# A change to a kernel

A Trainium2 kernel in Tile. Each change is traced through the code before it is run; then its result is given, and at the end why.

## The inputs

From the reference program:

~~~python
D_MODEL = 1024
BATCH = 1
SEQ = 512
DEPTH = 1
GRID_W = 64
CTX_LEN = 256
N_HEADS = 8
N_KV_HEADS = 2
HEAD_DIM = 128
ROPE_THETA = 10000.0
Q_BLOCK = 128
CONV_DIM = 512
CONV_WIDTH = 31
FFN_DIM = 2816
FFN_CONV_WIDTH = 3
EPS = 1e-6
Q_DIM = N_HEADS * HEAD_DIM
KV_DIM = N_KV_HEADS * HEAD_DIM
IN_DIM = Q_DIM + 2 * KV_DIM + 2 * CONV_DIM + 2 * D_MODEL
SPLITS = (Q_DIM, Q_DIM + KV_DIM, Q_DIM + 2 * KV_DIM, Q_DIM + 2 * KV_DIM + 2 * CONV_DIM)
kernel_name = 'hybrid_gqa_conformer_convglu_dit_block'
_drawn_inputs = setup_inputs
def setup_inputs(seed: int = 0) -> dict:
    key = jax.random.key(seed)
    ks = jax.random.split(key, 24)
    def nrm(k, shape, scale):
        return jax.random.normal(k, shape, jnp.float32) * scale
    return {
        'x': nrm(ks[0], (BATCH, SEQ, D_MODEL), 1.0),
        'c': nrm(ks[1], (BATCH, D_MODEL), 1.0),
        'ctx': nrm(ks[2], (BATCH, CTX_LEN, D_MODEL), 1.0),
        'c_ctx': nrm(ks[3], (D_MODEL,), 1.0),
        'w_mod': nrm(ks[4], (DEPTH, D_MODEL, 6 * D_MODEL), 0.5 * D_MODEL ** -0.5),
        'b_mod': nrm(ks[5], (DEPTH, 6 * D_MODEL), 0.02),
        'norm1_g': 1.0 + nrm(ks[6], (DEPTH, D_MODEL), 0.02),
        'w_in': nrm(ks[7], (DEPTH, D_MODEL, IN_DIM), D_MODEL ** -0.5),
        'q_norm_g': 1.0 + nrm(ks[8], (DEPTH, HEAD_DIM), 0.02),
        'k_norm_g': 1.0 + nrm(ks[9], (DEPTH, HEAD_DIM), 0.02),
        'w_attn_out': nrm(ks[10], (DEPTH, Q_DIM, D_MODEL), Q_DIM ** -0.5),
        'conv_dw_w': nrm(ks[11], (DEPTH, CONV_WIDTH, CONV_DIM), CONV_WIDTH ** -0.5),
        'conv_dw_b': nrm(ks[12], (DEPTH, CONV_DIM), 0.02),
        'conv_ln_g': 1.0 + nrm(ks[13], (DEPTH, CONV_DIM), 0.02),
        'conv_ln_b': nrm(ks[14], (DEPTH, CONV_DIM), 0.02),
        'w_conv_out': nrm(ks[15], (DEPTH, CONV_DIM, D_MODEL), CONV_DIM ** -0.5),
        'w_out': nrm(ks[16], (DEPTH, D_MODEL, D_MODEL), D_MODEL ** -0.5),
        'norm2_g': 1.0 + nrm(ks[17], (DEPTH, D_MODEL), 0.02),
        'w_up': nrm(ks[18], (DEPTH, D_MODEL, 2 * FFN_DIM), D_MODEL ** -0.5),
        'ffn_dw_w': nrm(ks[19], (DEPTH, FFN_CONV_WIDTH, FFN_DIM), FFN_CONV_WIDTH ** -0.5),
        'ffn_dw_b': nrm(ks[20], (DEPTH, FFN_DIM), 0.02),
        'w_down': nrm(ks[21], (DEPTH, FFN_DIM, D_MODEL), FFN_DIM ** -0.5),
        'final_g': 1.0 + nrm(ks[22], (D_MODEL,), 0.02),
    }
def setup_inputs(seed=0):
    import zlib
    import numpy as np
    out = dict(_drawn_inputs(seed))
    spreads = {}
    factors = {'ctx': 8.0,
     'c_ctx': 3.155,
     'b_mod': 2.851,
     'norm1_g': 8.0,
     'q_norm_g': 8.0,
     'k_norm_g': 8.0,
     'conv_dw_b': 22.758,
     'conv_ln_g': 34.018,
     'conv_ln_b': 35.22,
     'norm2_g': 8.0,
     'ffn_dw_b': 23.725,
     'final_g': 8.132}
    for name, (base, spread) in spreads.items():
        noise = np.random.default_rng([zlib.crc32(name.encode()), seed]).standard_normal(out[name].shape)
        drawn = base * np.exp(spread * noise) if base else spread * noise
        out[name] = __import__('jax').numpy.asarray(drawn.astype(out[name].dtype))
    for name, factor in factors.items():
        out[name] = (out[name] * factor).astype(out[name].dtype)
    return out
~~~

## The kernel

This version passes the check below.

~~~python
from contextlib import ExitStack, contextmanager
import numpy as np
import concourse.bass as bass
import concourse.tile as tile
from concourse import mybir
from concourse.masks import make_identity
F32 = mybir.dt.float32
F32R = mybir.dt.float32r
AF = mybir.ActivationFunctionType
ALU = mybir.AluOpType
AX = mybir.AxisListType
P = 128
D = 1024
KT = D // P
T = 512
TT = T // P
CTX = 256
NH = 8
HD = 128
CONV = 512
CT = CONV // P
TAPS = 31
FFN = 2816
FT = FFN // P
EPS = 1e-6
GRID_W = 64
THETA = 10000.0
CH = 2048
GROUPS = ((0, 11), (11, 7), (18, 4))
CB = 2 * 512 + 32
FIRST = "m0 x0 r0 m1 w0 a0 r1 m2 w1 r2 a1 b0 m3 r3 a2 b1 a3 b2 b3"
WHOLE = (("sh1", 0), ("sc1", 0), ("sc1", 1))
Q_ORDER = "quqqq|uusfufsfsfsf"
KV_LAG, Q_LAG = 3, 3
KV_TAPS = (3, 4, 4, 3, 3, 2, 2, 1, 3, 2, 0, 2, 0, 0, 1, 1, 2, 1, 0, 0)
HEAD_TAPS = (0, 0, 0, 1, 1, 1, 1, 0)
GATE_TAPS = (6, 8, 4)
EARLY, AHEAD = 48, 6
HEAD_FILL = (2, 4, 5, 4, 5, 4, 4, 4)
PV_FIRST = (3, 4, 5)
LN_AT = (3, 4, 6)
MOD_IN = (0, 5, 6, 9, 11, 11)
MOD_OUT = (1, 6, 7, 10, 12, 12)
V_C, V_CC, V_BMOD, V_N1, V_N2 = 0, 8, 16, 64, 72
V_CW, V_CB, V_LG, V_LB = 80, 204, 208, 212
V_FW, V_FB = 216, 282
NV = 304
def cols(w, lo, hi):
    k = w.shape[0] // P
    return w[:, lo:hi].reshape(k, P, hi - lo).transpose(1, 0, 2).reshape(P, -1)
def krows(w, k0, k1, lo, hi):
    return cols(w[k0 * P : k1 * P], lo, hi)
def layout(inp):
    f = lambda n: np.asarray(inp[n])
    w_mod = f("w_mod")[0]
    w_in = f("w_in")[0]
    perm = np.concatenate([np.arange(0, HD, 2), np.arange(1, HD, 2)])
    nqk = (NH + 2) * HD
    qk = w_in[:, :nqk].reshape(D, NH + 2, HD)[:, :, perm].reshape(D, nqk)
    chunks, at = [], {}
    def put(name, a):
        at[name] = len(chunks)
        if a.shape[1] < CH:
            a = np.concatenate([a, np.zeros((P, CH - a.shape[1]), a.dtype)], 1)
        chunks.append(a)
    two = lambda p, q: np.concatenate([p, q], 1)
    w_up, w_dn = f("w_up")[0], f("w_down")[0]
    w_ao, w_co, w_o = f("w_attn_out")[0], f("w_conv_out")[0], f("w_out")[0]
    for j in range(4):
        put(("sc1", j), cols(w_mod, D + 256 * j, D + 256 * j + 256))
        put(("sh1", j), cols(w_mod, 256 * j, 256 * j + 256))
    for name, o in (("g1", 2 * D), ("sh2", 3 * D), ("sc2", 4 * D), ("g2", 5 * D)):
        for j in range(4):
            put((name, j), krows(w_mod, 4 * (j % 2), 4 * (j % 2) + 4, o + 512 * (j // 2), o + 512 * (j // 2) + 512))
    u0, g0 = 1536, 2560
    blk = lambda w, o, i, n=P: cols(w, o + n * i, o + n * i + n)
    for i in range(CT):
        put(("u", i), two(blk(w_in, u0 + CONV, i), blk(w_in, u0, i)))
    kv = np.concatenate([qk[:, D:], w_in[:, 1280:1536]], 1)
    for h in range(2):
        put(("kv", h), krows(kv, 4 * h, 4 * h + 4, 0, 512))
        put(("q0", h), krows(qk, 4 * h, 4 * h + 4, 0, 512))
        put(("q1", h), krows(qk, 4 * h, 4 * h + 4, 512, 1024))
    for j in range(0, 4, 2):
        put(("ga", j // 2), two(blk(w_in, g0, j), blk(w_in, g0, j + 1)))
        put(("ya", j // 2), two(blk(w_ao, 0, j), blk(w_ao, 0, j + 1)))
    for j in range(4, KT):
        put(("gy", j), two(blk(w_in, g0, j), blk(w_ao, 0, j)))
    gb = [blk(w_in, g0 + D, j) for j in range(KT)]
    yb = [blk(w_co, 0, j) for j in range(KT)]
    for j in range(2):
        put(("gz", j), two(gb[2 * j], gb[2 * j + 1]))
    for j in range(4, KT):
        put(("gz", j - 2), two(gb[j], yb[j - 4]))
    for j in range(4, KT, 2):
        put(("gz", 4 + j // 2), two(yb[j], yb[j + 1]))
    for j in range(2):
        for h in range(2):
            put(("wo", j, h), krows(w_o, 4 * h, 4 * h + 4, 512 * j, 512 * j + 512))
    for i in range(FT):
        put(("f", i), two(blk(w_up, 0, i), blk(w_up, FFN, i)))
    for f0, nf in GROUPS:
        for j in range(2):
            for k in range(f0, f0 + nf, 4):
                put(("wd", k, j), krows(w_dn, k, min(k + 4, f0 + nf), 512 * j, 512 * j + 512))
    wts = np.stack(chunks)
    vc = lambda a: a.reshape(-1, P).T
    cw = f("conv_dw_w")[0].reshape(TAPS, CT, P).transpose(2, 1, 0).reshape(P, CT * TAPS)
    fw = f("ffn_dw_w")[0].reshape(3, FT, P).transpose(2, 1, 0).reshape(P, FT * 3)
    vecs = np.concatenate(
        [
            vc(f("c")[0]), vc(f("c_ctx")), vc(f("b_mod")[0]), vc(f("norm1_g")[0]),
            vc(f("norm2_g")[0]), cw, vc(f("conv_dw_b")[0]), vc(f("conv_ln_g")[0]),
            vc(f("conv_ln_b")[0]), fw, vc(f("ffn_dw_b")[0]),
        ],
        1,
    )
    rows = np.concatenate(
        [f("q_norm_g")[0][perm], f("k_norm_g")[0][perm], f("b_mod")[0][2 * D : 3 * D],
         f("b_mod")[0][5 * D :], f("final_g")]
    )[None, :]
    half = HD // 2
    inv = np.float32(THETA) ** (-np.arange(0, half, 2, dtype=np.float32) / np.float32(half))
    r = np.repeat(np.arange(T // GRID_W, dtype=np.float32), GRID_W)
    col = np.tile(np.arange(GRID_W, dtype=np.float32), T // GRID_W)
    ang = np.concatenate([r[:, None] * inv, col[:, None] * inv], -1).astype(np.float32)
    cs = np.stack([np.cos(ang), np.sin(ang)]).astype(np.float32)
    rope = cs.reshape(2, TT, P, half).transpose(2, 0, 1, 3).reshape(P, 2 * TT * half)
    arrays = {
        "x": f("x")[0], "ctx": f("ctx")[0], "wts": wts, "vecs": vecs, "rows": rows,
        "rope": rope,
    }
    return {k: np.ascontiguousarray(v) for k, v in arrays.items()}, at
def body(tc, x_d, ctx_d, wts_d, vecs_d, rows_d, rope_d, out_d, at):
    nc = tc.nc
    es = ExitStack()
    V, S, G, PE = nc.vector, nc.scalar, nc.gpsimd, nc.tensor
    def pool(name, bufs=1, stack=es, **kw):
        return stack.enter_context(tc.tile_pool(name=name, bufs=bufs, reuse_waits="tile", **kw))
    def psum(name, stack):
        return pool(name, 1, stack, space=bass.MemoryType.PSUM)
    hlp = pool("hlp")
    cst = pool("cst")
    wp = pool("wp")
    slot = [cst.tile([P, 2, T], F32R, name=f"s{i}") for i in range(19)]
    cbuf = [cst.tile([P, CB], F32, name=f"cb{i}") for i in range(CT)]
    def split(src, hi, lo):
        a = S.copy(hi, src)
        b = V.tensor_tensor(lo, src, hi.bitcast(F32), ALU.subtract)
        return a.ins, b.ins
    def fetch(name, n=CH):
        raw = wp.tile([P, CH], F32, tag="raw", name="raw", bufs=3)
        nc.sync.dma_start(raw[:, :n], wts_d[at[name], :, :n])
        return raw
    done = []
    def weights(name, w, n=CH):
        raw = fetch(name, n)
        out = []
        for o in range(0, n, 1024):
            m = min(1024, n - o)
            t = hlp.tile([P, 2, 1024], F32R, tag="hl", name="hl", bufs=4)
            done[:] = split(raw[:, o : o + m], t[:, 0, :m], t[:, 1, :m])
            out.append(t[:, :, :m].rearrange("p a (k c) -> p a k c", c=w))
        return out
    def mm3(out, l, r, start, stop):
        l, r = (a if isinstance(a, tuple) else (a[:, 0], a[:, 1]) for a in (l, r))
        PE.matmul(out, lhsT=l[0], rhs=r[0], start=start, stop=False)
        PE.matmul(out, lhsT=l[0], rhs=r[1], start=False, stop=False)
        PE.matmul(out, lhsT=l[1], rhs=r[0], start=False, stop=stop)
    def mm_k(o, w, src, n=KT):
        for k in range(n):
            mm3(o, w[:, :, k], src[k], k == 0, k == n - 1)
    tok = lambda t, n=P: slice(t * P, t * P + n)
    flat = lambda t: t.rearrange("p a b -> p (a b)")
    vecs = cst.tile([P, NV], F32, name="vecs")
    nc.sync.dma_start(vecs, vecs_d)
    ident = cst.tile([P, P], F32, name="ident")
    make_identity(nc, ident)
    ones = cst.tile([P, P], F32, name="ones")
    G.memset(ones, 1.0)
    mhalf = cst.tile([P, 4], F32, name="mhalf")
    G.memset(mhalf, -0.5)
    vcol = lambda o, n=1: vecs[:, o : o + n]
    gq = cst.tile([P, 2, HD], F32, name="gq")
    def rsqrt(dst, ss, n, f=1.0):
        V.tensor_scalar(dst, ss, f / n, f * EPS, ALU.mult, ALU.add)
        G.tensor_tensor(dst, dst, mhalf[:, : dst.shape[1]], ALU.pow)
    cs = cst.tile([P, KT, 2], F32, name="cs")
    th = cst.tile([P, 16], F32, name="th")
    S.activation(th, vcol(V_C, 16), AF.Tanh, scale=0.5)
    V.scalar_tensor_tensor(th, th, 1.0, vcol(V_C, 16), ALU.add, ALU.mult)
    V.tensor_scalar(cs, th.rearrange("p (c k) -> p k c", c=2), 0.5, None, ALU.mult)
    bs = cst.tile([P, 16], F32, name="bs")
    V.tensor_scalar(bs[:, 0:8], vcol(V_BMOD + 8, 8), 1.0, None, ALU.add)
    V.tensor_scalar(bs[:, 8:16], vcol(V_BMOD + 32, 8), 1.0, None, ALU.add)
    cwh = vcol(V_CW, CT * TAPS)
    V.tensor_scalar(cwh, cwh, 0.5, None, ALU.mult)
    A1, B1, A1c, B1c, A2, B2 = (cst.tile([P, 8], F32, name=f"m{i}") for i in range(6))
    def small(n, tag):
        return cst.tile([P, n], F32, tag=tag, name=tag, bufs=4)
    def gemv_steps(part, r, k0, c):
        for k in range(r.shape[1]):
            s = cs[:, k0 + k, c : c + 1]
            if k0 + k == 0:
                yield V.tensor_scalar(part, r[:, k], s, None, ALU.mult)
            else:
                yield V.scalar_tensor_tensor(part, r[:, k], s, part, ALU.mult, ALU.add)
    def gemv(*a):
        for _ in gemv_steps(*a):
            pass
    def new_part():
        return cst.tile([P, 512], F32, tag="part", name="part", bufs=2)
    def to_cols(pt, part, n):
        for h in range(n):
            PE.matmul(pt[:, h : h + 1], lhsT=part[:, tok(h)], rhs=ones[:, 0:1], start=True, stop=True)
    def half_row(name, jj):
        part = new_part()
        for h in range(2):
            raw = fetch((name, 2 * jj + h))
            gemv(part, raw.rearrange("p (k c) -> p k c", c=512), 4 * h, 0)
        return part
    sixths = (("g1", 0), ("g1", 1), ("sc2", 0), ("sc2", 1), ("sh2", 0), ("sh2", 1))
    parts = {}
    def mod2(i):
        parts[i] = half_row(*sixths[i])
    def mod2_steps(i):
        n, jj = sixths[i]
        raw = [fetch((n, 2 * jj + h)) for h in range(2)]
        for _ in range(AHEAD):
            yield None
        parts[i] = new_part()
        for h in range(2):
            yield from gemv_steps(parts[i], raw[h].rearrange("p (k c) -> p k c", c=512), 4 * h, 0)
    def gate_row(pt, dst, part, j, f):
        PE.matmul(pt, lhsT=ones, rhs=part, start=True, stop=True)
        d = dst[:, 512 * j : 512 * j + 512]
        V.tensor_tensor(d, pt, d, ALU.add)
        if f != 1.0:
            V.tensor_scalar(d, d, f, None, ALU.mult)
    def normed(xt, xn, junk):
        ss, rs = small(1, "ss"), small(1, "rs")
        S.activation(junk, xt, AF.Square, accum_out=ss)
        rsqrt(rs, ss, D)
        V.tensor_scalar(xn, xt, rs, None, ALU.mult)
    pP = ExitStack()
    hx = slot[0:8]
    kx = slot[8:10]
    kc = [slot[10][:, :, g * CTX : (g + 1) * CTX] for g in range(2)]
    hc = [slot[11 + k // 2][:, :, (k % 2) * CTX : (k % 2) * CTX + CTX] for k in range(KT)]
    qT = slot[15:19] + slot[11:15]
    vs = [(cst.tile([P, HD], F32R, name=f"va{s}"), cst.tile([P, HD], F32, name=f"vb{s}")) for s in range(6)]
    yp = pool("yp")
    y4 = lambda shape, dt=F32: yp.tile(shape, dt, tag="y", name="y", bufs=2)
    p0s = ExitStack()
    ps = psum("ps0", p0s)
    acc = lambda: ps.tile([P, 512], F32, tag="acc", name="acc", bufs=2)
    trp = lambda: ps.tile([P, 512], F32, tag="tr", name="tr", bufs=2)
    bank = lambda: ps.tile([P, 512], F32, tag="bank", name="bank", bufs=4)
    pA = ExitStack()
    tp = pool("tp", stack=pA)
    tmp = lambda: tp.tile([P, T], F32, tag="tmp", name="tmp", bufs=3)
    TABq = tp.tile([P, 2, TT, HD], F32, tag="tabq", name="tabq", bufs=1)
    mark = [None]
    def heads(a):
        return a.rearrange("p (h c) -> p h c", c=HD)
    def head_scale(src, n, f, rs, junk):
        ss = small(4, "ssq")
        for h in range(n):
            S.activation(junk[:, tok(h)], src[:, tok(h)], AF.Square, accum_out=ss[:, h : h + 1])
        rsqrt(rs, ss[:, :n], HD, f)
    def roped(src, n, t, tab, out, b):
        a, b, src = heads(out), heads(b), heads(src)
        V.tensor_tensor(a[:, :n], src[:, :n], tab[:, 0, t : t + 1, :].broadcast_to([P, n, HD]), ALU.mult)
        V.tensor_tensor(b[:, :n], src[:, :n], tab[:, 1, t : t + 1, :].broadcast_to([P, n, HD]), ALU.mult)
        V.tensor_tensor(a[:, :n, 0:64], a[:, :n, 0:64], b[:, :n, 64:128], ALU.subtract)
        mark[0] = V.tensor_tensor(a[:, :n, 64:128], a[:, :n, 64:128], b[:, :n, 0:64], ALU.add).ins
        return a
    qs = cst.tile([P, 2, TT, 4], F32, name="qs")
    def q_norm(src, c, t, out):
        b = tmp()
        head_scale(src, 4, HD, qs[:, c, t], b)
        return roped(src, 4, t, TABq, out, b)
    def q_put(a, c, t):
        pt = trp()
        for h in range(4):
            PE.transpose(pt[:, tok(h)], a[:, h], ident)
        for h in range(4):
            d = qT[4 * c + h][:, :, tok(t)]
            split(pt[:, tok(h)], d[:, 0], d[:, 1])
    def project(o, wq, src, h, t):
        for k in range(4):
            kk = 4 * h + k
            w = wq[k] if len(wq) == 4 else wq[k // 2][:, :, k % 2]
            mm3(o, src[kk][:, :, tok(t)], w, kk == 0, kk == KT - 1)
    with ExitStack() as p0:
        sp = pool("sp", stack=p0)
        kt = lambda: sp.tile([P, 256], F32, tag="kt", name="kt", bufs=8)
        qt = lambda: sp.tile([P, T], F32, tag="qt", name="qt", bufs=4)
        def kv_norm(src, s):
            rs, qn = small(4, "rsq"), kt()
            head_scale(src, 2, 1.0, rs[:, :2], qn)
            for h in range(2):
                S.activation(qn[:, tok(h)], src[:, tok(h)], AF.Copy, scale=rs[:, h : h + 1])
            split(src[:, 256:384], vs[s][0], vlo[:, s])
            S.copy(vs[s][1], src[:, 384:512])
            if s < TT:
                return roped(qn, 2, s, TABk, kt(), qn)
            qn = heads(qn)
            mark[0] = V.tensor_tensor(qn, qn, gq[:, 1:2, :].broadcast_to([P, 2, HD]), ALU.mult).ins
            return qn
        def kv_put(a, s):
            pt = trp()
            for g in range(2):
                PE.transpose(pt[:, tok(g)], a[:, g], ident)
            for g in range(2):
                d = kx[g][:, :, tok(s)] if s < TT else kc[g][:, :, tok(s - TT)]
                split(pt[:, tok(g)], d[:, 0], d[:, 1])
        xt = [cbuf[t][:, 0:D] for t in range(TT)]
        ct = [y4([P, D]) for t in range(2)]
        def modulated(src, k, a, b, dst, n):
            pt = trp()
            for t in range(n):
                PE.transpose(pt[:, tok(t)], src[t][:, tok(k)], ident)
            w = n * P
            h = tmp()
            S.activation(h[:, :w], pt[:, :w], AF.Identity, bias=b[:, k : k + 1], scale=a[:, k : k + 1])
            return split(h[:, :w], dst[:, 0], dst[:, 1])
        cs4 = sp.tile([P, KT, 32], F32, name="cs4")
        G.memset(cs4, 0.0)
        V.tensor_copy(cs4[:, :, 0:2], cs)
        sel = sp.tile([P, 2], F32, name="sel")
        V.tensor_tensor(sel, ident[:, 0:2], ident[:, 32:34], ALU.add)
        for i in (64, 96):
            V.tensor_tensor(sel, sel, ident[:, i : i + 2], ALU.add)
        def mod_rows(name, j):
            r = fetch((name, j)).rearrange("p (k c) -> p k c", c=256)
            pt = acc()
            if (name, j) in WHOLE:
                n = 2
                for k in range(KT):
                    PE.matmul(pt[0:n, 0:256], lhsT=cs[:, k], rhs=r[:, k], start=k == 0, stop=k == KT - 1)
            else:
                n = P
                for k in range(KT):
                    q = 32 * (k % 4)
                    PE.matmul(
                        pt[q : q + 32, 0:256], lhsT=cs4[:, k], rhs=r[:, k], start=k < 4, stop=k >= 4,
                        tile_position=(0, q),
                    )
            row = sp.tile([n, 256], F32, tag="row", name="row", bufs=2)
            V.tensor_copy(row, pt[0:n, 0:256])
            return row, sel if n == P else ident[0:2, 0:2]
        def to_col2(pt, row):
            for h in range(2):
                PE.matmul(pt[:, 2 * h : 2 * h + 2], lhsT=row[0][:, tok(h)], rhs=row[1], start=True, stop=True)
            return pt[:, 0:4].rearrange("p (h c) -> p c h", c=2)
        ub = [[bank(), bank()], [bank(), bank()]]
        wu = {}
        def mod_x(j):
            s = slice(2 * j, 2 * j + 2)
            pt = acc()
            r1 = mod_rows("sh1", j)
            r2 = mod_rows("sc1", j)
            sc = to_col2(pt[:, 4:8], r2)
            for i, a in enumerate((A1, A1c)):
                V.tensor_tensor(a[:, s], sc[:, i], bs[:, s], ALU.add)
                V.tensor_tensor(a[:, s], a[:, s], vcol(V_N1, 8)[:, s], ALU.mult)
            sh = to_col2(pt[:, 0:4], r1)
            for i, b in enumerate((B1, B1c)):
                V.tensor_tensor(b[:, s], sh[:, i], vcol(V_BMOD, 8)[:, s], ALU.add)
        def rows_x(j):
            for k in (2 * j, 2 * j + 1):
                modulated(xt, k, A1, B1, hx[k], TT)
        def u_mm(j, ks):
            for k in ks:
                for i in range(2):
                    mm3(ub[j][i], wu[j][i][:, :, k], hx[k], k == 0, k == KT - 1)
        after = []
        for op in FIRST.split():
            n = int(op[1])
            if op[0] == "x":
                for t in range(TT):
                    nc.sync.dma_start(xt[t], x_d[tok(t), :])
                for t in range(TT):
                    normed(xt[t], xt[t], flat(slot[8 + t]))
            elif op[0] == "m":
                mod_x(n)
            elif op[0] == "r":
                with ExitStack() as q:
                    for i in after:
                        q.enter_context(tc.issue_after(i))
                    rows_x(n)
            elif op[0] == "w":
                wu[n] = weights(("u", n), P)
                after = list(done)
            else:
                u_mm("ab".index(op[0]), (2 * n, 2 * n + 1))
        cin = [b[:, 0 : T + TAPS - 1] for b in cbuf]
        cacc = [b[:, CB - T : CB] for b in cbuf]
        def glu_b(b):
            tb = tmp()
            S.activation(tb, b, AF.Tanh, scale=0.5)
            return tb
        def glu_a(i, tb, a):
            V.scalar_tensor_tensor(cin[i][:, 15 : 15 + T], tb, 1.0, a, ALU.add, ALU.mult)
            G.memset(cin[i][:, 0:15], 0.0)
            G.memset(cin[i][:, 15 + T :], 0.0)
        for i in range(2):
            glu_a(i, glu_b(ub[i][0]), ub[i][1])
        for t in range(2):
            nc.sync.dma_start(ct[t], ctx_d[tok(t), :])
            normed(ct[t], ct[t], flat(slot[8 + t]))
        TABk = sp.tile([P, 2, TT, HD], F32, name="tabk")
        rp = sp.tile([P, T], F32, name="rp")
        nc.sync.dma_start(gq, rows_d[:, 0:256].partition_broadcast(P))
        nc.sync.dma_start(rp, rope_d)
        rp = rp.rearrange("p (a t c) -> p a t c", a=2, t=TT)
        for i, tab in ((1, TABk), (0, TABq)):
            for ab in range(2):
                for h in range(2):
                    s = slice(h * 64, h * 64 + 64)
                    V.tensor_tensor(tab[:, ab, :, s], rp[:, ab], gq[:, i : i + 1, s].broadcast_to([P, TT, 64]), ALU.mult)
        def conv_taps():
            for i in range(CT):
                for j in range(TAPS):
                    w = cwh[:, i * TAPS + j : i * TAPS + j + 1]
                    if j == 0:
                        yield V.tensor_scalar(cacc[i], cin[i][:, 0:T], w, vcol(V_CB + i), ALU.mult, ALU.add)
                    else:
                        yield V.scalar_tensor_tensor(cacc[i], cin[i][:, j : j + T], w, cacc[i], ALU.mult, ALU.add)
        def conv_steps():
            m = None
            for n, op in enumerate(conv_taps()):
                yield op
                if n + 1 == EARLY:
                    m = mod2_steps(0)
                if m:
                    for op in m:
                        if op is None:
                            break
                        yield op
                    else:
                        m = None
        taps = conv_steps()
        def conv(n):
            with tc.issue_after(mark[0]):
                for _ in range(n):
                    next(taps, None)
        kv_taps = iter(KV_TAPS)
        pk = [bank() for t in range(TT)] + [None, None]
        raw = fetch(("kv", 0))
        for k in range(4):
            split(raw[:, 512 * k : 512 * k + 512], qT[k][:, 0], qT[k][:, 1])
        wk = qT[0:4], weights(("kv", 1), 512)
        for t in range(TT):
            project(pk[t], wk[0], hx, 0, t)
            for k in (2 * t, 2 * t + 1):
                mark[0] = modulated(ct, k, A1c, B1c, hc[k], 2)[1]
            conv(next(kv_taps))
        vlo = y4([P, 8, HD], F32R)
        puts, now = [], [0]
        def put(lag, f, *a):
            puts.append((now[0] + lag, f, a))
        def tick():
            now[0] += 1
            while puts and puts[0][0] <= now[0]:
                _, f, a = puts.pop(0)
                f(*a)
        for t in range(TT):
            project(pk[t], wk[1], hx, 1, t)
            tick()
            put(KV_LAG, kv_put, kv_norm(pk[t], t), t)
            conv(next(kv_taps))
        def conv_u(i):
            w = weights(("u", i), P)
            for g in range(2):
                o = acc()
                for k in range(KT):
                    mm3(o, w[g][:, :, k], hx[k], k == 0, k == KT - 1)
                    if k == 3:
                        yield
                if g == 0:
                    tb = glu_b(o)
                else:
                    glu_a(i, tb, o)
                yield
        pk[4:] = [acc(), acc()]
        wq = weights(("q0", 0), 512)
        for t in range(2):
            project(pk[4 + t], wk[0], hc, 0, t)
            tick()
            conv(next(kv_taps))
        for t in range(2):
            project(pk[4 + t], wk[1], hc, 1, t)
            tick()
            put(KV_LAG, kv_put, kv_norm(pk[4 + t], 4 + t), 4 + t)
            conv(next(kv_taps))
        pq = [bank() for t in range(TT)]
        for t in range(TT):
            if t == 1:
                wq1 = weights(("q0", 1), 512)
            project(pq[t], wq, hx, 0, t)
            tick()
            conv(next(kv_taps))
        u = conv_u(2)
        t = 0
        q_in, q_out = Q_ORDER.split("|")
        for op in q_in:
            if op == "q":
                project(pq[t], wq1, hx, 1, t)
                tick()
                put(Q_LAG, q_put, q_norm(pq[t], 0, t, qt()), 0, t)
                conv(next(kv_taps))
                t += 1
            else:
                next(u)
                tick()
        p0s.close()
        ps = psum("ps1", pP)
        two = lambda: ps.tile([P, 2, 512], F32, tag="sc", name="sc", bufs=2)
    with ExitStack() as p1:
        ap_ = pool("ap_", stack=p1)
        pr = {}
        def scores(h, t):
            sc = flat(two())[:, : T + CTX]
            q = qT[h][:, :, tok(t)]
            mm3(sc[:, 0:T], q, kx[h // 4], True, True)
            mm3(sc[:, T : T + CTX], q, kc[h // 4], True, True)
            mx, sm = small(1, "ss"), small(1, "rs")
            V.tensor_reduce(mx, sc, AX.X, ALU.max, negate=True)
            pt = ap_.tile([P, T + CTX], F32, tag="pr", name="pr", bufs=7)
            r = qs[:, h // 4, t, h % 4 : h % 4 + 1]
            V.tensor_tensor(mx, mx, r, ALU.mult)
            S.activation(pt, sc, AF.Exp, bias=mx, scale=r, accum_out=sm)
            mark[0] = V.reciprocal(sm, sm).ins
            S.activation(pt, pt, AF.Copy, scale=sm)
            pr[h, t] = pt
        def fillers():
            wq = weights(("q1", 0), 512) + weights(("q1", 1), 512)
            qa = {}
            for t in range(TT):
                o = acc()
                for k in range(KT):
                    mm3(o, hx[k][:, :, tok(t)], wq[k // 2][:, :, k % 2], k == 0, k == KT - 1)
                    if k == 3:
                        yield
                    if k == 0 and t:
                        q_put(qa[t - 1], 1, t - 1)
                qa[t] = q_norm(o, 1, t, tmp())
                yield
            yield
            q_put(qa[3], 1, 3)
            yield
            yield from conv_u(3)
            for j in range(2):
                yl.append(y4([P, 2, T]))
                for i, w in enumerate(weights(("ga", j), P)):
                    o = acc()
                    for k in range(KT):
                        mm3(o, w[:, :, k], hx[k], k == 0, k == KT - 1)
                        if k == 3:
                            yield
                    S.activation(yl[j][:, i], o, AF.Tanh, scale=0.5)
                    yield
        yl = []
        fill = fillers()
        pv = {}
        t = 0
        for op in q_out:
            if op == "s":
                while any(f is q_put and a[2] == t for _, f, a in puts):
                    tick()
                scores(0, t)
                t += 1
            else:
                next(u if op == "u" else fill)
                tick()
        assert not puts
        vx = lambda s: kx[0][:, :, tok(s)] if s < TT else kc[0][:, :, tok(s - TT)]
        def values(h, s, pT):
            if s == 0:
                pv[h] = acc()
            v = (vs[s][0], vlo[:, s]) if h < 4 else (vx(s)[:, 0], vx(s)[:, 1])
            mm3(pv[h], v, pT, s == 0, s == 5)
            if s == 5:
                split(pv[h], qT[h][:, 0], qT[h][:, 1])
        last = None
        for h in range(NH):
            for s in range(6):
                pt = trp()
                for t in range(TT):
                    PE.transpose(pt[:, tok(t)], pr[h, t][:, tok(s)], ident)
                if h % 4 == s == 0:
                    plo = tp.tile([P, 2, T], F32R, tag="tabq", name="plo", bufs=1) if h else y4([P, 2, T], F32R)
                pT = ap_.tile([P, T], F32R, tag="pT", name="pT", bufs=3), plo[:, s % 2]
                split(pt, *pT)
                if h == 3:
                    split(vs[s][1], vx(s)[:, 0], vx(s)[:, 1])
                if h in PV_FIRST and last is not None:
                    values(*last)
                if s < TT and h + 1 < NH:
                    scores(h + 1, s)
                if h not in PV_FIRST and last is not None:
                    values(*last)
                last = (h, s, pT)
                conv(HEAD_TAPS[h])
                if s >= HEAD_FILL[h]:
                    next(fill, None)
        values(*last)
        for _ in fill:
            pass
    pA.close()
    pP.close()
    attn = qT
    pE = ExitStack()
    p2 = ExitStack()
    ps = psum("ps2", pE)
    acc = lambda: ps.tile([P, 512], F32, tag="acc", name="acc", bufs=8)
    rows = pool("rows", stack=pE)
    g1b = rows.tile([P, D], F32, name="g1b")
    ex = [rows.tile([P, 2, T], F32R, name="ex")]
    bp = pool("bp", stack=p2)
    tmp = lambda: bp.tile([P, T], F32, tag="tmp", name="tmp", bufs=3)
    ya = [yl[j // 2][:, j % 2] for j in range(4)] + [bp.tile([P, T], F32, name=f"ya{j}") for j in range(4)]
    nc.scalar.dma_start(g1b, rows_d[:, 256 : 256 + D].partition_broadcast(P))
    def branch_a(j, w):
        o = acc()
        mm_k(o, w, attn)
        V.scalar_tensor_tensor(ya[j], ya[j], 1.0, o, ALU.add, ALU.mult)
    def mod2_out(i):
        n, jj = sixths[i]
        if n == "g1":
            return gate_row(acc(), g1b, parts[i], jj, 0.5)
        pt = acc()
        to_cols(pt, parts[i], 4)
        d = slice(4 * jj, 4 * jj + 4)
        if n == "sc2":
            V.tensor_tensor(A2[:, d], pt[:, 0:4], bs[:, 8 + 4 * jj : 12 + 4 * jj], ALU.add)
            V.tensor_tensor(A2[:, d], A2[:, d], vcol(V_N2 + 4 * jj, 4), ALU.mult)
        else:
            V.tensor_tensor(B2[:, d], pt[:, 0:4], vcol(V_BMOD + 24 + 4 * jj, 4), ALU.add)
    def mod2_step(n):
        for i in range(6):
            if MOD_OUT[i] == n:
                mod2_out(i)
        for i in range(1, 6):
            if MOD_IN[i] == n:
                mod2(i)
    def chan_sum(tiles):
        s_ = bp.tile([P, T], F32, tag="ln", name="ln", bufs=2)
        V.tensor_tensor(s_, tiles[0], tiles[1], ALU.add)
        V.tensor_tensor(s_, s_, tiles[2], ALU.add)
        V.tensor_tensor(s_, s_, tiles[3], ALU.add)
        return s_
    co = slot[8:11] + ex
    sq = [c[:, 0:T] for c in cin]
    def ln_mean():
        mu = bp.tile([P, T], F32, tag="ln", name="mu", bufs=2)
        o = acc()
        PE.matmul(o, lhsT=ones, rhs=chan_sum(cacc), start=True, stop=True)
        S.activation(mu, o, AF.Copy, scale=1.0 / CONV)
        for i in range(CT):
            V.tensor_tensor(cacc[i], cacc[i], mu, ALU.subtract)
            S.activation(sq[i], cacc[i], AF.Square)
        return chan_sum(sq)
    def ln_var(s_):
        o = acc()
        to_cols(o, s_, TT)
        rc = small(4, "rsq")
        rsqrt(rc, o[:, 0:TT], CONV)
        for t in range(TT):
            V.tensor_scalar(s_[:, tok(t)], ident, rc[:, t : t + 1], None, ALU.mult)
    def ln_out(s_):
        rs = acc()
        PE.matmul(rs, lhsT=ones, rhs=s_, start=True, stop=True)
        for i in range(CT):
            z, tz = cacc[i], sq[i]
            V.tensor_tensor(z, z, rs, ALU.mult)
            S.activation(z, z, AF.Identity, bias=vcol(V_LB + i), scale=vcol(V_LG + i))
            S.activation(tz, z, AF.Tanh, scale=0.5)
            V.scalar_tensor_tensor(z, tz, 1.0, z, ALU.add, ALU.mult)
            S.activation(co[i][:, 0], z, AF.Copy, scale=0.5)
            V.scalar_tensor_tensor(co[i][:, 1], z, 0.5, co[i][:, 0].bitcast(F32), ALU.mult, ALU.subtract)
    M = hx
    gbs = []
    def gate_b(w):
        o = acc()
        mm_k(o, w, hx)
        gb = bp.tile([P, T], F32, tag="gb", name="gb", bufs=5)
        S.activation(gb, o, AF.Tanh, scale=0.5)
        gbs.append(gb)
    def merged(j, w):
        o = acc()
        mm_k(o, w, co, CT)
        t = tmp()
        V.scalar_tensor_tensor(t, gbs[j], 1.0, o, ALU.add, ALU.mult)
        V.tensor_tensor(ya[j], ya[j], t, ALU.add)
    def gy(j):
        wg, wy = weights(("gy", j), P)
        o = acc()
        mm_k(o, wg, hx)
        S.activation(ya[j], o, AF.Tanh, scale=0.5)
        branch_a(j, wy)
    def steps():
        yield
        for j in range(4, 8):
            gy(j)
            yield
        for j in range(2):
            for i, w in enumerate(weights(("ya", j), P)):
                branch_a(2 * j + i, w)
                yield
        for j in range(2):
            for i, w in enumerate(weights(("gz", j), P)):
                gate_b(w)
                yield
    for n, _ in enumerate(steps()):
        if n < LN_AT[0]:
            for _ in range(GATE_TAPS[n]):
                next(taps, None)
        if n == LN_AT[0]:
            for _ in taps:
                pass
            s_ = ln_mean()
        if n == LN_AT[1]:
            ln_var(s_)
        if n == LN_AT[2]:
            ln_out(s_)
        mod2_step(n)
    for j in range(2, 6):
        wg, wy = weights(("gz", j), P, 1536)
        gate_b(wg)
        merged(j - 2, wy)
    for j in range(6, 8):
        w = weights(("gz", j), P, 1024)[0]
        merged(2 * j - 8, w[:, :, 0:4])
        merged(2 * j - 7, w[:, :, 4:8])
    for j in range(KT):
        split(ya[j], M[j][:, 0], M[j][:, 1])
    p2.close()
    fp = pool("fp", stack=pE)
    tmp = lambda: fp.tile([P, T], F32, tag="tmp", name="tmp", bufs=4)
    g2b, fgb = flat(yl[0]), flat(yl[1])
    extra = [fp.tile([P, 2, T], F32R, name=f"e{i}") for i in range(2)]
    x2 = [b[:, 0:D] for b in cbuf]
    for t in range(TT):
        nc.sync.dma_start(x2[t], x_d[tok(t), :])
    ws = slot[11:19] + slot[8:11] + ex
    wo = {}
    for j, h in ((0, 0), (0, 1), (1, 0)):
        raw = fetch(("wo", j, h))
        for k in range(4):
            wo[j, 4 * h + k] = d = ws.pop(0)
            split(raw[:, 512 * k : 512 * k + 512], d[:, 0], d[:, 1])
    for i, w in enumerate(weights(("wo", 1, 1), 512)):
        wo[1, 4 + 2 * i], wo[1, 5 + 2 * i] = w[:, :, 0], w[:, :, 1]
    hx2 = M
    def out_proj(t, j):
        o = acc()
        for k in range(KT):
            mm3(o, M[k][:, :, tok(t)], wo[j, k], k == 0, k == KT - 1)
        m = tmp()
        d = slice(512 * j, 512 * j + 512)
        V.tensor_tensor(m, o, g1b[:, d], ALU.mult)
        V.tensor_tensor(x2[t][:, d], x2[t][:, d], m, ALU.add)
    def norm2(t):
        xn = fp.tile([P, D], F32, tag="xn", name="xn", bufs=2)
        normed(x2[t], xn, xn)
        return xn
    def norm2_t(t, xn):
        for kk in range(2):
            pt = acc()
            for k in range(4):
                PE.transpose(pt[:, tok(k)], xn[:, tok(4 * kk + k)], ident)
            for k in range(4):
                k_ = 4 * kk + k
                h = tmp()
                S.activation(h[:, :P], pt[:, tok(k)], AF.Identity, bias=B2[:, k_ : k_ + 1], scale=A2[:, k_ : k_ + 1])
                d = hx2[k_][:, :, tok(t)]
                split(h[:, :P], d[:, 0], d[:, 1])
    for t, j in ((0, 0), (1, 0), (0, 1), (1, 1)):
        out_proj(t, j)
    xa = norm2(0), norm2(1)
    out_proj(2, 0)
    norm2_t(0, xa[0])
    out_proj(2, 1)
    norm2_t(1, xa[1])
    xa = norm2(2)
    out_proj(3, 0)
    out_proj(3, 1)
    norm2_t(2, xa)
    xa = norm2(3)
    act_free = slot[8:19] + ex + extra
    act = {}
    ap1s = [fp.tile([P, T + 2], F32, name=f"ap{i}") for i in range(2)]
    for t in ap1s:
        G.memset(t[:, 0:1], 0.0)
        G.memset(t[:, T + 1 : T + 2], 0.0)
    nc.scalar.dma_start(fgb, rows_d[:, 256 + 2 * D :].partition_broadcast(P))
    def up_mm(o, w, lo=0, hi=T):
        for k in range(KT):
            mm3(o[:, lo:hi], w[:, :, k], hx2[k][:, :, lo:hi], k == 0, k == KT - 1)
    def up_out(f, a, b):
        ap1 = ap1s[f % 2]
        S.copy(ap1[:, 1 : T + 1], a)
        fw = lambda j: vcol(V_FW + 3 * f + j)
        cv = tmp()
        V.tensor_scalar(cv, ap1[:, 1 : T + 1], fw(1), vcol(V_FB + f), ALU.mult, ALU.add)
        V.scalar_tensor_tensor(cv, ap1[:, 0:T], fw(0), cv, ALU.mult, ALU.add)
        V.scalar_tensor_tensor(cv, ap1[:, 2 : T + 2], fw(2), cv, ALU.mult, ALU.add)
        S.activation(cv, cv, AF.Gelu_apprx_tanh)
        V.tensor_tensor(cv, cv, b, ALU.mult)
        act[f] = d = act_free[f % len(act_free)]
        split(cv, d[:, 0], d[:, 1])
    def up(f):
        wa, wb = weights(("f", f), P)
        a, b = acc(), acc()
        up_mm(a, wa)
        up_mm(b, wb)
        up_out(f, a, b)
    def residual(t, po, lo, hi):
        m = tmp()[:, : hi - lo]
        V.tensor_tensor(m, po, g2b[:, lo:hi], ALU.mult)
        V.tensor_tensor(x2[t][:, lo:hi], x2[t][:, lo:hi], m, ALU.add)
    def down(po, t, f, w, f0, nf):
        mm3(po, act[f][:, :, tok(t)], w, f == f0, f == f0 + nf - 1)
    def last_rows(t, w, f0, nf):
        o = fp.tile([P, D], F32, tag="xn", name="o", bufs=2)
        e, rs = small(4, "rsq")[:, :1], small(1, "rs")
        cuts = (0, 512, 1024) if t < TT - 1 else (0, 512, 768, 1024)
        for lo, hi in zip(cuts, cuts[1:]):
            po = acc()[:, : hi - lo]
            for i in range(nf):
                v = w[lo // 512][i // 2][:, :, i % 2, lo % 512 : lo % 512 + hi - lo]
                down(po, t, f0 + i, v, f0, nf)
            residual(t, po, lo, hi)
            ss = small(1, "ss")
            S.activation(o[:, lo:hi], x2[t][:, lo:hi], AF.Square, accum_out=ss)
            if lo == 0:
                V.tensor_scalar(e, ss, 1.0 / D, EPS, ALU.mult, ALU.add)
            else:
                V.scalar_tensor_tensor(e, ss, 1.0 / D, e, ALU.mult, ALU.add)
        G.tensor_tensor(rs, e, mhalf[:, :1], ALU.pow)
        V.tensor_tensor(x2[t][:, 0:512], x2[t][:, 0:512], fgb[:, 0:512], ALU.mult)
        S.activation(o[:, 0:512], x2[t][:, 0:512], AF.Copy, scale=rs)
        nc.scalar.dma_start(out_d[tok(t), 0:512], o[:, 0:512])
        V.scalar_tensor_tensor(o[:, 512:], x2[t][:, 512:], rs, fgb[:, 512:], ALU.mult, ALU.mult)
        nc.sync.dma_start(out_d[tok(t), 512:], o[:, 512:])
    first = [(weights(("f", f), P), acc(), acc()) for f in range(2)]
    for f, lo in ((0, 0), (1, 0), (0, 256), (1, 256)):
        w, a, b = first[f]
        up_mm(a, w[0], lo, lo + 256)
        up_mm(b, w[1], lo, lo + 256)
        if (f, lo) == (1, 0):
            norm2_t(3, xa)
        if lo:
            up_out(f, a, b)
    nc.scalar.dma_start(g2b, rows_d[:, 256 + D : 256 + 2 * D].partition_broadcast(P))
    for f0, nf in GROUPS:
        for f in range(max(f0, 2), f0 + nf):
            up(f)
            if f in (6, 8):
                part = half_row("g2", (f - 6) // 2)
            if f in (7, 9):
                gate_row(acc(), g2b, part, (f - 7) // 2, 1.0)
        if nf > 4:
            for j in range(2):
                po = [acc() for _ in range(TT)]
                for k in range(f0, f0 + nf, 4):
                    n = min(4, f0 + nf - k)
                    w = weights(("wd", k, j), 512, 512 * n)
                    for t in range(TT):
                        for i in range(n):
                            down(po[t], t, k + i, w[i // 2][:, :, i % 2], f0, nf)
                for t in range(TT):
                    residual(t, po[t], 512 * j, 512 * j + 512)
        else:
            w = [weights(("wd", f0, j), 512, 512 * nf) for j in range(2)]
            for t in range(TT):
                last_rows(t, w, f0, nf)
    pE.close()
    es.close()
def kernel(**inputs):
    import concourse.bacc as bacc
    from concourse.bass_utils import run_bass_kernel_spmd as run
    arrays, at = layout(inputs)
    nc = bacc.Bacc("TRN2", target_bir_lowering=False, num_devices=1)
    d = {
        n: nc.dram_tensor(f"in_{n}", a.shape, F32, kind="ExternalInput").ap()
        for n, a in arrays.items()
    }
    out = nc.dram_tensor("out_0", (T, D), F32, kind="ExternalOutput").ap()
    with tile.TileContext(nc) as tc:
        body(tc, d["x"], d["ctx"], d["wts"], d["vecs"], d["rows"], d["rope"], out, at)
    r = run(nc, [{f"in_{n}": a for n, a in arrays.items()}], core_ids=[0])
    return r.results[0]["out_0"].reshape(1, T, D)
~~~

## The check

Each version is built for the chip and then run in the instruction-level simulator with its race detector on. The run must end, and the outputs must be finite and agree with the reference within bounds. A version can fail by a data race, a semaphore race, a deadlock, NaN or inf, wrong values, a read of memory that it has not written, or a refusal by the build. The simulator fills memory that was never written with NaN and refuses most reads of bytes that still belong to an earlier tile. Tile gives a tile its slot at its first write; tiles of one tag take their slots in the order in which the code first writes them, while other ready work may be reordered; a deadlock over slots is found when the kernel is built.

## Change 1, to the kernel above

~~~diff
--- before.py
+++ after.py
@@ -73,7 +73,7 @@
         for j in range(4):
             put((name, j), krows(w_mod, 4 * (j % 2), 4 * (j % 2) + 4, o + 512 * (j // 2), o + 512 * (j // 2) + 512))
     u0, g0 = 1536, 2560
-    blk = lambda w, o, i, n=P: cols(w, o + n * i, o + n * i + n)
+    blk = lambda w, o, i, n=P: cols(w, o + n * i, o + n * i + n).reshape(P, -1, n)[:, :, ::-1].reshape(P, -1)
     for i in range(CT):
         put(("u", i), two(blk(w_in, u0 + CONV, i), blk(w_in, u0, i)))
     kv = np.concatenate([qk[:, D:], w_in[:, 1280:1536]], 1)
@@ -160,7 +160,8 @@
             m = min(1024, n - o)
             t = hlp.tile([P, 2, 1024], F32R, tag="hl", name="hl", bufs=4)
             done[:] = split(raw[:, o : o + m], t[:, 0, :m], t[:, 1, :m])
-            out.append(t[:, :, :m].rearrange("p a (k c) -> p a k c", c=w))
+            v = t[:, :, :m].rearrange("p a (k c) -> p a k c", c=w)
+            out.append(v[:, :, :, ::-1] if w == P else v)
         return out
     def mm3(out, l, r, start, stop):
         l, r = (a if isinstance(a, tuple) else (a[:, 0], a[:, 1]) for a in (l, r))
~~~

### Trace

1. Hunk 1 alters the host lambda `blk`: the `[P, k*n]` result of `cols` is viewed as `[P, k, n]`, its last axis reversed, and flattened again. It touches the DRAM array `wts` only.
 Hunk 2 alters the return of `weights`: for `w == P` each `hl` view `[P, 2, k, 128]` is indexed with `::-1` on its last dim. Tag `hl`, its 4 slots, the DMA and the `split` writes are untouched. No semaphore, pool or PSUM bank changes.

2. Host shapes. `blk(w_in, u0, i)` gives `[128, 8*128]`; `reshape(P, -1, n)` gives `[128, 8, 128]`, and reversing keeps the shape. `blk(w_co, 0, j)` has k = 4, giving `[128, 4, 128]` and then `[128, 512]`. `two` of two k = 8 blocks is 2048 wide. `("gz", 2)` is 1024 + 512 = 1536, padded by `put`. `("gz", 6)` is 1024, padded. Widths, offsets and `at` are as before. The last reshape copies, so no negative numpy stride reaches `np.stack`.

3. Is every reversed chunk read through a reversed view? `blk` feeds `u`, `ga`, `ya`, `gy`, `gz` and `f`. Their readers are `weights(("u", n), P)`, `weights(("u", i), P)`, `weights(("ga", j), P)`, `weights(("ya", j), P)`, `weights(("gy", j), P)`, `weights(("gz", j), P)` with lengths 2048, 1536 and 1024, and `weights(("f", f), P)`. All pass `P`, and none uses bare `fetch`.

4. Conversely, does any `w == P` call read an unreversed chunk? `kv`, `q0`, `q1`, `wo` and `wd` come from `krows` and are read with 512, or through `fetch` with 512-column slices. The modulation chunks come from `cols` or `krows` and use `fetch`. None takes the new branch, so the pairing is complete.

5. Index arithmetic. For row block k, host position c holds original column 127 - c. `split` copies raw to `t` in place order, so hi and lo both hold that order. The view starts at element 128k + 127 and steps -1, ending at 128k. View index m therefore reads position 127 - m, original column m. For k = 0 it covers 127 down to 0; for k = 3, 511 down to 384; for k = 7, 1023 down to 896. Nothing leaves the 1024-element row.

6. The second chunk of `("gz", 2)`: o = 1024, m = 512, view `[P, 2, 4, 128]`. `merged` calls `mm_k(o, w, co, CT)` with k = 0..3, all written. For `("gz", 6)`, `w[:, :, 0:4]` and `w[:, :, 4:8]` slice the k dim, which is not reversed; each gives one yb block, as before.

7. Which operand receives the view? `mm_k`, `u_mm`, `conv_u` and `up_mm` all pass it as `l`; `mm3` takes `a[:, 0]` and `a[:, 1]`, giving `lhsT` of 128 partitions by 128 columns at step -1. Output partition m comes from column m, so biases from `vcol`, gates and conv taps meet the same channels. `down`, `project` and `out_proj` put 512-wide weights on the moving side and are unaffected.

8. Is a negative step legal on TensorE? Partitions still come from dim 0 with one row per step; only the free dim turns. The Trainium skill's tensor engine page lists weight column steps from -1,023 to 1,024 for fast weight load, so a negative stationary step is encodable; fp32 does not take that fast path, and no rule there forbids the step otherwise. The start 127 elements on is still a multiple of 4 bytes.

9. Does slicing with `::-1` lower properly? The slicing code is left out. The access-pattern form is [step, count] with an offset, which can express it; whether the slice operator accepts it is not shown.

10. Ordering: the reads cover exactly the bytes of the old reads, in the same tiles. Dependence on the two `split` writes and the slot release are over the same range, if range tracking handles a negative step; that code is also unseen. `done[:]`, used by `issue_after`, still records the splits.

11. Weighing: the value and coverage checks close. The riskiest access is `v[:, :, :, ::-1]` as stationary operand; values close by the matching `[:, :, ::-1]` in `blk`. The residual risk is a build refusal of the negative step, which no printed line shows. The forecast is a pass.

Verdict before the run: it passes the check (chance of passing: 66 in 100).

### Result

The version was refused by the build.

~~~text
AssertionError: matmul: the stationary operand (lhsT) lowers to [[2048, 128], [-1, 128]], whose free dimension has a negative step; the compiler back end reads the stationary operand back to front, so lhsT cannot be reversed (the compiler back end: "RHS AP cannot have negative stride")
  line 895, in kernel: body(tc, d["x"], d["ctx"], d["wts"], d["vecs"], d["rows"], d["rope"], out, at)
  line 398, in body: u_mm("ab".index(op[0]), (2 * n, 2 * n + 1))
  line 378, in u_mm: mm3(ub[j][i], wu[j][i][:, :, k], hx[k], k == 0, k == KT - 1)
  line 168, in mm3: PE.matmul(out, lhsT=l[0], rhs=r[0], start=start, stop=False)
~~~

## Trying a fix

The build refuses `lhsT` of the first `PE.matmul` in `mm3`, reached from `u_mm`: it lowers to [[2048, 128], [-1, 128]]. The 2048 is the row of an `hl` tile, 2 * 1024 elements, over 128 partitions. The -1 comes from `out.append(v[:, :, :, ::-1] if w == P else v)`, set off by hunk 2; steps 7 and 8 followed this operand but took its step as legal. Every `w == P` view goes to `mm3` as `l`, so `ga`, `ya`, `gy`, `gz` and `f` would fail as `u` does. The reversed host blocks need their columns turned back before TensorE loads them. The two reads of `raw` in `split` are the one place that all these chunks pass, and they run on ScalarE and VectorE; turning them there leaves `hl` in original order with unit steps.

~~~diff
--- before.py
+++ after.py
@@ -160,7 +160,8 @@
             m = min(1024, n - o)
             t = hlp.tile([P, 2, 1024], F32R, tag="hl", name="hl", bufs=4)
-            done[:] = split(raw[:, o : o + m], t[:, 0, :m], t[:, 1, :m])
             v = t[:, :, :m].rearrange("p a (k c) -> p a k c", c=w)
-            out.append(v[:, :, :, ::-1] if w == P else v)
+            src = raw[:, o : o + m].rearrange("p (k c) -> p k c", c=w)
+            done[:] = split(src[:, :, ::-1] if w == P else src, v[:, 0], v[:, 1])
+            out.append(v)
         return out
     def mm3(out, l, r, start, stop):
~~~

Position c of a block holds column 127 - c, so the reversed source puts column m at place m of both hi and lo. The low part subtracts matching elements, and every `lhsT` is unit-step again. Tiles, counts and instructions stay the same. The message shows that `::-1` slicing lowers. The remaining risk is a negative input step on ScalarE or VectorE, or its dependency range; the three-dimensional shapes match, so a pass is likely. Chance of passing: 86 in 100.

The patched version passed the check.

The pass confirms that `split` may read `raw` at a step of -1 and that the forward `lhsT` builds with right values; the patched version was not run on a chip. The patch cures the fault and keeps the host reversal, but gives up the reversed view on TensorE's operand. "the one place that all these chunks pass" is false: they also pass the DMA in `fetch` and the writes into `t`.

## Why change 1 failed

The rule comes from the build's message: the compiler back end reads the stationary operand back to front, so the `lhsT` of a plain matmul like these may not have a negative step in its free dimension. The matching host reversal kept the numbers consistent, but the operand is refused before any value is computed. Before the change, `weights` returned forward views, so these matmuls never met the rule.

On a chip. The build refuses this version, so no program exists and nothing reaches a chip.

The trace in hindsight. Step 8 went wrong in what it concluded from "a negative stationary step is encodable". It took the fast-weight-load range, -1,023 to 1,024 elements, as evidence that `lhsT` may be reversed in general. That range is a condition for one load mode, which fp32 does not take, as the step itself says. The range and the message do not sit easily together, and for this operand the message decides.

The printed code showed the exact operand, as step 7 noted. What was missing was the builder's rule on it, which the message supplies.

Step 9 asked whether the slice is accepted. It is: the message prints the lowered pattern, and the refusal comes at the matmul. Step 10's doubt about range tracking did not come true for the reversed reads of `raw` in the patched version, which passed. Step 11 named the right access as riskiest but ranked it below a pass. The host pairing in steps 2 to 6 recounts correctly, and the pass of the patched version, which keeps that host layout, bears it out.

To carry over. When a change reverses a view that feeds a matmul, find which operand receives it: the build refuses a negative free step on the `lhsT` of a plain matmul (no `perf_mode`), while reversed sources of the ScalarE copy and the VectorE subtraction in `split` passed the check in this kernel. An encodable step range given for one load mode does not show that the builder accepts the operand.
